# A change to a kernel

A Trainium2 kernel in Tile. Each change is traced through the code before it is run; then its result is given, and at the end why.

## The inputs

From the reference program:

~~~python
D_MODEL = 1024
BATCH = 1
SEQ = 512
DEPTH = 2
HGRN_HEADS = 4
HGRN_DK = D_MODEL // (2 * HGRN_HEADS)
HGRN_DV = D_MODEL // (2 * HGRN_HEADS)
RET_HEADS = 4
RET_DK = D_MODEL // (2 * RET_HEADS)
RET_DV = D_MODEL // (2 * RET_HEADS)
LIN_CHUNK = 64
EVEN_COLS = [HGRN_HEADS * HGRN_DK, HGRN_HEADS * HGRN_DK, HGRN_HEADS * HGRN_DV, HGRN_HEADS * HGRN_DV,
             RET_HEADS * RET_DK, RET_HEADS * RET_DK, RET_HEADS * RET_DV, RET_HEADS * RET_DV]
EVEN_MIX_OUT = HGRN_HEADS * HGRN_DV + RET_HEADS * RET_DV
NSA_HD = 64
NSA_HEADS = D_MODEL // NSA_HD
NSA_KV_GROUPS = 2
CMP_BLOCK = 32
CMP_STRIDE = 16
SLC_BLOCK = 64
SLC_TOPN = 16
WINDOW = 512
Q_BLOCK = 128
KVW = NSA_KV_GROUPS * NSA_HD
ODD_COLS = [NSA_HEADS * NSA_HD, KVW, KVW, KVW, KVW, KVW, KVW, 3 * NSA_HEADS]
FFN_HIDDEN = ((8 * D_MODEL // 3 + 255) // 256) * 256
N_EVEN = (DEPTH + 1) // 2
N_ODD = DEPTH // 2
RMS_EPS = 1e-6
NEG_INF = -1e30
FORCE_SCORE = 1e9
kernel_name = "hgrn2_retention_nsa_hybrid"
def setup_inputs(seed: int = 0) -> dict:
    key = jax.random.key(seed)
    ks = jax.random.split(key, 20)
    f32 = jnp.float32
    w = lambda k, shape, fan_in: jax.random.normal(k, shape, f32) * (fan_in ** -0.5)
    gain = lambda k, shape: 1.0 + 0.02 * jax.random.normal(k, shape, f32)
    even_in = sum(EVEN_COLS)
    odd_in = sum(ODD_COLS)
    return {
        'x': jax.random.normal(ks[0], (BATCH, SEQ, D_MODEL), f32),
        'mix_norm': gain(ks[1], (DEPTH, D_MODEL)),
        'ffn_norm': gain(ks[2], (DEPTH, D_MODEL)),
        'final_norm': gain(ks[3], (D_MODEL,)),
        'even_w_in': w(ks[4], (N_EVEN, D_MODEL, even_in), D_MODEL),
        'hgrn_lower_bounds': 0.1 * jax.random.normal(ks[5], (N_EVEN + 1, HGRN_HEADS * HGRN_DK), f32),
        'hgrn_out_norm': gain(ks[6], (N_EVEN, HGRN_DV)),
        'ret_out_norm': gain(ks[7], (N_EVEN, RET_DV)),
        'even_w_out': w(ks[8], (N_EVEN, EVEN_MIX_OUT, D_MODEL), EVEN_MIX_OUT),
        'odd_w_in': w(ks[9], (N_ODD, D_MODEL, odd_in), D_MODEL),
        'cmp_pos_k': 0.1 * jax.random.normal(ks[10], (N_ODD, CMP_BLOCK, NSA_HD), f32),
        'cmp_pos_v': 0.1 * jax.random.normal(ks[11], (N_ODD, CMP_BLOCK, NSA_HD), f32),
        'cmp_w1_k': w(ks[12], (N_ODD, CMP_BLOCK * NSA_HD, NSA_HD), CMP_BLOCK * NSA_HD),
        'cmp_w2_k': w(ks[13], (N_ODD, NSA_HD, NSA_HD), NSA_HD),
        'cmp_w1_v': w(ks[14], (N_ODD, CMP_BLOCK * NSA_HD, NSA_HD), CMP_BLOCK * NSA_HD),
        'cmp_w2_v': w(ks[15], (N_ODD, NSA_HD, NSA_HD), NSA_HD),
        'odd_w_out': w(ks[16], (N_ODD, NSA_HEADS * NSA_HD, D_MODEL), NSA_HEADS * NSA_HD),
        'ffn_w_gate_up': w(ks[17], (DEPTH, D_MODEL, 2 * FFN_HIDDEN), D_MODEL),
        'ffn_w_down': w(ks[18], (DEPTH, FFN_HIDDEN, D_MODEL), FFN_HIDDEN),
    }
def setup_inputs(seed=0):
    import zlib
    import numpy as np
    out = dict(_drawn_inputs(seed))
    spreads = {}
    factors = {'ffn_norm': 2.953,
     'final_norm': 9.016,
     'hgrn_lower_bounds': 8.0,
     'hgrn_out_norm': 6.027,
     'ret_out_norm': 6.029,
     'cmp_pos_k': 64.0,
     'cmp_pos_v': 8.0,
     'cmp_w1_k': 7.149,
     'cmp_w2_k': 7.677}
    for name, (base, spread) in spreads.items():
        noise = np.random.default_rng([zlib.crc32(name.encode()), seed]).standard_normal(out[name].shape)
        drawn = base * np.exp(spread * noise) if base else spread * noise
        out[name] = __import__('jax').numpy.asarray(drawn.astype(out[name].dtype))
    for name, factor in factors.items():
        out[name] = (out[name] * factor).astype(out[name].dtype)
    return out
~~~

## The kernel

This version passes the check below.

~~~python
import math
from collections import deque
import numpy as np
import concourse.bacc as bacc
import concourse.bass as bass
import concourse.tile as tile
from concourse import mybir
from concourse.bass_utils import run_bass_kernel_spmd
F32 = mybir.dt.float32
F32R = mybir.dt.float32r
U8 = mybir.dt.uint8
AF = mybir.ActivationFunctionType
ALU = mybir.AluOpType
AX = mybir.AxisListType
PSUM = bass.MemoryType.PSUM
P = 128
T = 512
D = 1024
KD = D // P
FH = 2816
NF = FH // P
GROUPS = (8, 7, 7)
WN = 1024
WS = 512
WB = 8
NT = T // P
EPS = 1e-6
NEG = -1e30
NHEAD = 16
XB = 8
QB = 10
PB = 3
SB = 3
RB = 3
LEVELS = (16, 8, 4, 2, 1)
C_GAIN = 0
C_LB = 40
C_HN = 48
C_RN = 49
C_POS = 50
C_VALID = 82
C_N = 83
class Core:
    def __init__(self, tc, io, dbg=None):
        self.tc, self.nc, self.io, self.dbg = tc, tc.nc, io, dbg
    def weight(self, ap, pool=False):
        nc = self.nc
        n = ap.shape[1]
        raw = self.wp.tile([P, WN], F32, tag="raw", name="raw", bufs=RB)
        nc.sync.dma_start(raw[:, :n], ap)
        out = []
        for o in range(0, n, WS):
            m = min(WS, n - o)
            wh = self.wp.tile([P, WS], F32R, tag="wh", name="wh", bufs=WB)
            wl = self.wp.tile([P, WS], F32R, tag="wl", name="wl", bufs=WB)
            nc.scalar.copy(wh[:, :m], raw[:, o:o + m])
            (nc.gpsimd if pool else nc.vector).tensor_tensor(wl[:, :m], raw[:, o:o + m], wh.bitcast(F32)[:, :m],
                                                             ALU.subtract)
            out.append((wh, wl))
        return out
    def mm3(self, ps, ah, al, bh, bl, start, stop):
        mm = self.nc.tensor.matmul
        mm(ps, ah, bh, start=start, stop=False)
        mm(ps, ah, bl, start=False, stop=False)
        return mm(ps, al, bh, start=False, stop=stop)
    def dense_t(self, ps, w, xs):
        n = len(xs)
        for k, (xh, xl) in enumerate(xs):
            wh, wl = w[k * P // WS]
            c = slice(k * P % WS, k * P % WS + P)
            self.mm3(ps, wh[:, c], wl[:, c], xh, xl, k == 0, k == n - 1)
    def norm_tile(self, k, h, gain, acc):
        nc = self.nc
        g = self.par[:, C_GAIN + 8 * gain + k:C_GAIN + 8 * gain + k + 1]
        xh = self.sp.tile([P, T], F32R, tag="xh", name="xh", bufs=XB)
        xl = self.sp.tile([P, T], F32R, tag="xl", name="xl", bufs=XB)
        nc.scalar.activation(xh, h, AF.Identity, scale=g)
        nc.vector.scalar_tensor_tensor(xl, h, g, xh.bitcast(F32), ALU.mult, ALU.subtract)
        self.square(k, h, acc)
        return xh, xl
    def square(self, k, h, acc):
        nc = self.nc
        if k == 0:
            nc.scalar.activation(acc, h, AF.Square)
        else:
            sq = self.sp.tile([P, T], F32, tag="tmp", name="sq", bufs=2)
            nc.scalar.activation(sq, h, AF.Square)
            nc.vector.tensor_tensor(acc, acc, sq, ALU.add)
    def rstd(self, ps, n, out):
        nc = self.nc
        t = self.sp.tile([P, T], F32, tag="tmp", name="rt", bufs=2)
        nc.scalar.activation(t, ps, AF.Ln, bias=self.eps, scale=1.0 / n)
        nc.scalar.activation(out, t, AF.Exp, scale=-0.5)
        nc.vector.scalar_tensor_tensor(t, out, -0.5 / n, out, ALU.mult, ALU.mult)
        nc.vector.scalar_tensor_tensor(t, ps, n * EPS, t, ALU.add, ALU.mult)
        nc.vector.scalar_tensor_tensor(out, t, 1.5, out, ALU.add, ALU.mult)
    def row_rstd(self, acc, psp):
        nc = self.nc
        ps = psp.tile([P, T], F32, tag="mm", name="ps_n")
        nc.tensor.matmul(ps, self.ones, acc, start=True, stop=True)
        r = self.sp.tile([P, T], F32, tag="rstd", name="rstd", bufs=1)
        self.rstd(ps, D, r)
        return r
    def token_rstd(self, r, psp):
        nc = self.nc
        ps = psp.tile([P, T], F32, tag="mm", name="ps_rt")
        for t in range(NT):
            nc.tensor.transpose(ps[:, t * P:(t + 1) * P], r[:, t * P:(t + 1) * P], self.ident)
        rt = self.sp.tile([P, NT], F32, tag="rtok", name="rtok", bufs=2)
        nc.vector.tensor_copy(rt, ps.rearrange("p (t c) -> p t c", c=P)[:, :, 0])
        return rt
    def sigmoid(self, out, z, e):
        nc = self.nc
        nc.vector.tensor_scalar(e, z, -44.0, None, ALU.max)
        nc.scalar.activation(e, e, AF.Exp, scale=-1.0)
        nc.scalar.activation(e, e, AF.Ln, bias=1.0)
        nc.vector.scalar_tensor_tensor(e, z, -1.0, e, ALU.mult, ALU.max)
        nc.scalar.activation(out, e, AF.Exp, scale=-1.0)
    def run(self):
        tc, nc, io = self.tc, self.nc, self.io
        with tc.tile_pool(name="sp", bufs=1) as sp, tc.tile_pool(name="wp", bufs=1) as wp, \
                tc.tile_pool(name="ps", bufs=2, space=PSUM) as psp:
            self.sp, self.wp, self.psp = sp, wp, psp
            self.par = sp.tile([P, C_N], F32, name="par")
            self.ident = sp.tile([P, P], F32, name="ident")
            self.ones = sp.tile([P, P], F32, name="ones")
            self.eps = sp.tile([P, 1], F32, name="eps")
            nc.scalar.preload_act_table_set("natural_log_exp_and_others")
            nc.vector.memset(self.ones, 1.0)
            nc.vector.memset(self.eps, EPS)
            nc.scalar.dma_start(self.par, io["par"])
            h = []
            for k in range(KD):
                t = sp.tile([P, T], F32, tag="h", name="h", bufs=KD)
                (nc.scalar if k % 2 else nc.sync).dma_start(t, io["x"][k])
                h.append(t)
            nc.scalar.dma_start(self.ident, io["ident"])
            self.h = h
            acc = sp.tile([P, T], F32, tag="acc", name="acc", bufs=1)
            xs = [self.norm_tile(k, h[k], 0, acc) for k in range(KD)]
            xs, acc = self.even(xs, acc)
            xs, acc = self.ffn(xs, acc, 0, 2)
            xs, acc = self.odd(xs, acc)
            self.ffn(xs, acc, 1, None)
    def residual(self, m, ps, gain, acc):
        nc = self.nc
        nc.vector.tensor_tensor(self.h[m], ps, self.h[m], ALU.add)
        if gain is None:
            self.square(m, self.h[m], acc)
            return None
        return self.norm_tile(m, self.h[m], gain, acc)
    def ffn(self, xs, acc, layer, next_gain):
        tc, nc, io, sp = self.tc, self.nc, self.io, self.sp
        with tc.tile_pool(name="fs", bufs=1) as fs, tc.tile_pool(name="fps", bufs=6, space=PSUM) as fps:
            r = None
            for half, size in enumerate(GROUPS):
                hid = []
                last = half == len(GROUPS) - 1
                for i in range(size):
                    j = sum(GROUPS[:half]) + i
                    pg = fps.tile([P, T], F32, tag="gu", name="pg")
                    self.dense_t(pg, self.weight(io["gu"][layer, 2 * j]), xs)
                    pu = fps.tile([P, T], F32, tag="gu", name="pu")
                    self.dense_t(pu, self.weight(io["gu"][layer, 2 * j + 1]), xs)
                    if r is None:
                        r = self.row_rstd(acc, self.psp)
                    g = fs.tile([P, T], F32, tag="g", name="g", bufs=2)
                    s = fs.tile([P, T], F32, tag="s", name="s", bufs=2)
                    hh = fs.tile([P, T], F32R, tag="hh", name="hh", bufs=11)
                    hl = fs.tile([P, T], F32R, tag="hl", name="hl", bufs=11)
                    nc.vector.tensor_tensor(g, pg, r, ALU.mult)
                    nc.scalar.activation(s, g, AF.Silu)
                    nc.vector.tensor_tensor(g, pu, r, ALU.mult)
                    nc.vector.tensor_tensor(g, s, g, ALU.mult)
                    nc.scalar.copy(hh, g)
                    nc.vector.tensor_tensor(hl, g, hh.bitcast(F32), ALU.subtract)
                    hid.append((hh, hl))
                out = []
                if last:
                    tc.keep_in_program_order(nc.scalar.preload_act_table_set("natural_log_exp_and_others"))
                    acc = sp.tile([P, T], F32, tag="acc", name="acc", bufs=1)
                for m in range(KD):
                    ps = self.psp.tile([P, T], F32, tag="mm", name="ps_d")
                    self.dense_t(ps, self.weight(io["dn"][layer, m, :, P * (j + 1 - size):P * (j + 1)]), hid)
                    if last:
                        out.append(self.residual(m, ps, next_gain, acc))
                    else:
                        nc.vector.tensor_tensor(self.h[m], ps, self.h[m], ALU.add)
            if next_gain is None:
                r = self.row_rstd(acc, self.psp)
                for m in range(KD):
                    o = fs.tile([P, T], F32, tag="g" if m % 2 else "s", name="o", bufs=2)
                    g = self.par[:, C_GAIN + 32 + m:C_GAIN + 33 + m]
                    nc.vector.scalar_tensor_tensor(o, self.h[m], g, r, ALU.mult, ALU.mult)
                    nc.sync.dma_start(io["out"][m], o)
            return out, acc
    def even(self, xs, acc):
        tc, nc, io, sp, psp = self.tc, self.nc, self.io, self.sp, self.psp
        with tc.tile_pool(name="es", bufs=1) as es, tc.tile_pool(name="eps", bufs=2, space=PSUM) as ep:
            self.es, self.ep = es, ep
            masks = es.tile([P, len(LEVELS) + 1, P], U8, name="masks")
            scan = es.tile([P, T], F32, name="scan")
            nc.scalar.dma_start(scan, io["scan"])
            for i in range(2):
                m = self.etile("dec", 2)
                nc.scalar.dma_start(m[:, :3 * P], io["masks"][:, 3 * P * i:3 * P * (i + 1)])
                nc.vector.tensor_copy(masks[:, 3 * i:3 * i + 3], m[:, :3 * P].rearrange("p (l c) -> p l c", c=P))
            self.masks, self.scan = masks, scan
            lb = es.tile([P, 4], F32, name="lb")
            oml = es.tile([P, 4], F32, name="oml")
            noml = es.tile([P, 4], F32, name="noml")
            b0 = self.par[:, C_LB:C_LB + 4]
            b1 = self.par[:, C_LB + 4:C_LB + 8]
            nc.vector.tensor_tensor(lb, b0, b1, ALU.max)
            nc.vector.tensor_tensor(oml, b1, lb, ALU.subtract)
            nc.vector.tensor_tensor(lb, b0, lb, ALU.subtract)
            nc.scalar.activation(oml, oml, AF.Exp)
            nc.scalar.activation(lb, lb, AF.Exp)
            nc.vector.tensor_tensor(oml, oml, lb, ALU.add)
            nc.vector.reciprocal(oml, oml)
            nc.vector.tensor_tensor(lb, lb, oml, ALU.mult)
            nc.vector.tensor_scalar(oml, lb, -1.0, 1.0, ALU.mult, ALU.add)
            nc.vector.tensor_scalar(noml, oml, -1.0, None, ALU.mult)
            self.lb, self.oml, self.noml = lb, oml, noml
            st = {}
            wq = {"h": deque(), "r": deque()}
            def advance(which, n):
                work = wq[which]
                while n and work:
                    try:
                        next(work[0])
                        n -= 1
                    except StopIteration:
                        work.popleft()
            def proj(col):
                ps = psp.tile([P, T], F32, tag="mm", name="ps_e")
                self.dense_t(ps, self.weight(io["ein"][col]), xs)
                return ps
            ps = proj(4)
            r = self.row_rstd(acc, psp)
            rt = self.token_rstd(r, psp)
            self.r = r
            def values(src, name):
                v = es.tile([P, NT, T], F32, name=name)
                pss = [psp.tile([P, T], F32, tag="mm", name="ps_v") if t < 2 else
                       ep.tile([P, T], F32, tag="lv", name="ps_v") for t in range(NT)]
                for c in range(4):
                    w = self.weight(src[c])
                    for t in range(NT):
                        tok = slice(t * P, (t + 1) * P)
                        for i in range(2):
                            k = 2 * c + i
                            xh, xl = xs[k]
                            self.mm3(pss[t], xh[:, tok], xl[:, tok], *w[i], k == 0, k == 7)
                for t in range(NT):
                    nc.scalar.activation(v[:, t], pss[t], AF.Identity, scale=rt[:, t:t + 1])
                return v
            def rqk(name, col):
                t = es.tile([P, T], F32, tag=name, name=name, bufs=2)
                nc.vector.tensor_tensor(t, proj(col), r, ALU.mult)
                return t
            self.hgrn_f(0, ps, st)
            for item in ("q0", "V", "f1", "q1", "g0", "f2", "q2", "g1", "f3", "q3", "W", "k0", "g2", "r0", "g4", "g3", "k1",
                         "r1", "g5", "k2", "r2", "g6", "k3", "r3", "g7"):
                op, i = item[0], int(item[1:] or 0)
                if op == "f":
                    self.hgrn_f(i, proj(4 + i), st)
                elif op == "q":
                    self.hgrn_q(i, proj(i), st)
                    if i:
                        wq["h"].append(self.hgrn(i, st))
                elif op == "V":
                    st["hv"] = values(io["ehv"], "hv")
                    wq["h"].append(self.hgrn(0, st))
                elif op == "W":
                    st["rv"] = values(io["erv"], "rv")
                elif op == "g":
                    self.gate(i, proj(12 + i if i < 4 else 24 + i), st)
                elif op == "k":
                    st["rk", i] = rqk("rk", 20 + i)
                elif op == "r":
                    st["rq", i] = rqk("rq", 16 + i)
                    wq["r"].append(self.retention(i, st))
                advance("h", 8 if op in "VW" else 4)
                advance("r", 2)
            advance("h", 1000)
            advance("r", 1000)
            outs = []
            for i in range(8):
                oh = sp.tile([P, T], F32R, tag="xh", name="oh", bufs=XB)
                ol = sp.tile([P, T], F32R, tag="xl", name="ol", bufs=XB)
                nc.scalar.copy(oh, st["gate", i])
                nc.vector.tensor_tensor(ol, st["gate", i], oh.bitcast(F32), ALU.subtract)
                outs.append((oh, ol))
            acc2 = sp.tile([P, T], F32, tag="acc", name="acc", bufs=1)
            res = []
            for m in range(KD):
                ps = psp.tile([P, T], F32, tag="mm", name="ps_eo")
                self.dense_t(ps, self.weight(io["eout"][m]), outs)
                res.append(self.residual(m, ps, 1, acc2))
            return res, acc2
    def etile(self, tag, bufs, dt=F32):
        return self.es.tile([P, T], dt, tag=tag, name=tag, bufs=bufs)
    def hgrn_f(self, hd, ps, st):
        nc = self.nc
        col = slice(hd, hd + 1)
        z = self.etile("z", 2)
        e = self.etile("e", 2)
        k = self.etile("hk", 3)
        c = self.etile("hc", 3)
        nc.vector.tensor_tensor(z, ps, self.r, ALU.mult)
        self.sigmoid(z, z, e)
        nc.scalar.activation(e, z, AF.Ln, bias=self.lb[:, col], scale=self.oml[:, col])
        nc.vector.tensor_scalar(k, z, self.noml[:, col], self.oml[:, col], ALU.mult, ALU.add)
        nc.vector.tensor_tensor_scan(c, self.scan, e, 0.0, ALU.mult, ALU.add)
        st["k", hd], st["c", hd] = k, c
    def hgrn_q(self, hd, ps, st):
        nc = self.nc
        z = self.etile("z", 2)
        e = self.etile("e", 2)
        q = self.etile("hq", 3)
        nc.vector.tensor_tensor(q, ps, self.r, ALU.mult)
        self.sigmoid(z, q, e)
        nc.vector.tensor_tensor(q, q, z, ALU.mult)
        st["q", hd] = q
    def gate(self, idx, ps, st):
        nc = self.nc
        z = self.etile("z", 2)
        e = self.etile("e", 2)
        g = self.etile("gate", 8)
        nc.vector.tensor_tensor(g, ps, self.r, ALU.mult)
        self.sigmoid(z, g, e)
        nc.vector.tensor_tensor(g, g, z, ALU.mult)
        st["gate", idx] = g
    def hgrn(self, hd, st):
        nc, es, ep = self.nc, self.es, self.ep
        mm = nc.tensor.matmul
        q, k, c = st["q", hd], st["k", hd], st["c", hd]
        at = [es.tile([P, T - P * b], F32, tag=f"at{b}", name="at", bufs=2) for b in range(NT)]
        for b in range(NT):
            nc.gpsimd.memset(at[b][:, :P], 0.0)
        yield
        def level(s):
            z = self.etile("zz", 2)
            e = self.etile("ee", 2)
            v4 = lambda a: a.rearrange("p (n two s) -> p n two s", two=2, s=s)
            c4, e4, z4 = v4(c), v4(e), v4(z)
            n = T // (2 * s)
            mid = c4[:, :, 0, s - 1:s].broadcast_to([P, n, s])
            nc.vector.tensor_tensor(e4[:, :, 0], mid, c4[:, :, 0], ALU.subtract)
            nc.vector.tensor_tensor(e4[:, :, 1], c4[:, :, 1], mid, ALU.subtract)
            nc.scalar.activation(e, e, AF.Exp)
            nc.vector.tensor_tensor(z4[:, :, 0], e4[:, :, 0], v4(k)[:, :, 0], ALU.mult)
            nc.vector.tensor_tensor(z4[:, :, 1], e4[:, :, 1], v4(q)[:, :, 1], ALU.mult)
            return z
        for s in (64, 32):
            z = level(s)
            yield
            ps = ep.tile([P, T], F32, tag="lv", name="ps_l")
            for b in range(NT):
                for u in range(0, P, 2 * s):
                    o = b * P + u
                    mm(ps[u:u + s, b * P + u + s:b * P + u + 2 * s], z[:, o:o + s], z[:, o + s:o + 2 * s],
                       start=True, stop=True)
            for b in range(NT):
                for u in range(0, P, 2 * s):
                    nc.vector.tensor_copy(at[b][u:u + s, u + s:u + 2 * s],
                                          ps[u:u + s, b * P + u + s:b * P + u + 2 * s])
            yield
        for i, s in enumerate(LEVELS + (0,)):
            if s:
                z = level(s)
                yield
            ps = ep.tile([P, T], F32, tag="lv", name="ps_l")
            for b in range(NT):
                o = slice(b * P, (b + 1) * P)
                if s:
                    mm(ps[:, o], z[:, o], z[:, o], start=True, stop=True)
                else:
                    mm(ps[:, o], k[:, o], q[:, o], start=True, stop=True)
            for b in range(NT):
                nc.vector.copy_predicated(at[b][:, :P], self.masks[:, i], ps[:, b * P:(b + 1) * P])
            yield
        c3 = c.rearrange("p (t s) -> p t s", s=P)
        e = self.etile("ee", 2)
        kr = self.etile("zz", 2)
        qp = self.etile("qp", 1)
        g = es.tile([P, NT], F32, tag="g", name="g", bufs=2)
        last = c3[:, :, P - 1:P].broadcast_to([P, NT, P])
        nc.vector.tensor_tensor(e.rearrange("p (t s) -> p t s", s=P), last, c3, ALU.subtract)
        nc.scalar.activation(e, e, AF.Exp)
        nc.vector.tensor_tensor(kr, e, k, ALU.mult)
        nc.scalar.activation(qp, c, AF.Exp)
        nc.vector.tensor_tensor(qp, qp, q, ALU.mult)
        nc.scalar.activation(g, c3[:, :, P - 1], AF.Exp)
        q2 = self.etile("qp2", 1)
        t2, t3 = slice(2 * P, 3 * P), slice(3 * P, 4 * P)
        nc.vector.tensor_scalar(q2[:, t2], qp[:, t2], g[:, 1:2], None, ALU.mult)
        nc.vector.tensor_scalar(q2[:, :P], qp[:, t3], g[:, 2:3], None, ALU.mult)
        nc.vector.tensor_scalar(q2[:, t3], q2[:, :P], g[:, 1:2], None, ALU.mult)
        yield
        for b in range(NT - 1):
            ps = ep.tile([P, T], F32, tag="lv", name="ps_i")
            kk = kr[:, b * P:(b + 1) * P]
            if b == 0:
                mm(ps[:, :P], kk, qp[:, P:2 * P], start=True, stop=True)
                mm(ps[:, P:3 * P], kk, q2[:, 2 * P:], start=True, stop=True)
            elif b == 1:
                mm(ps[:, :P], kk, qp[:, t2], start=True, stop=True)
                mm(ps[:, P:2 * P], kk, q2[:, :P], start=True, stop=True)
            else:
                mm(ps[:, :P], kk, qp[:, t3], start=True, stop=True)
            nc.scalar.copy(at[b][:, P:], ps[:, :T - P * (b + 1)])
        yield
        yield from self.head_out(hd, at, st["hv"], hd, C_HN, st)
    def retention(self, hd, st):
        nc, es, ep = self.nc, self.es, self.ep
        q, k = st["rq", hd], st["rk", hd]
        at = []
        dec = self.etile("dec", 2)
        nc.sync.dma_start(dec, self.io["dec"][hd])
        for b in range(NT):
            n = T - P * b
            ps = ep.tile([P, T], F32, tag="lv", name="ps_r")
            nc.tensor.matmul(ps[:, :n], k[:, b * P:(b + 1) * P], q[:, b * P:], start=True, stop=True)
            a = es.tile([P, n], F32, tag=f"at{b}", name="at", bufs=2)
            nc.vector.tensor_tensor(a, ps[:, :n], dec[:, :n], ALU.mult)
            at.append(a)
            yield
        yield from self.head_out(4 + hd, at, st["rv"], hd, C_RN, st)
    def head_out(self, idx, at, v, hd, gain, st):
        nc, es, ep = self.nc, self.es, self.ep
        po = ep.tile([P, T], F32, tag="po", name="po")
        for b in range(NT):
            nc.tensor.matmul(po[:, b * P:], v[:, b, hd * P:(hd + 1) * P], at[b], start=b == 0, stop=b == NT - 1)
        sq = self.etile("e", 2)
        nc.scalar.activation(sq, po, AF.Square)
        pn = ep.tile([P, T], F32, tag="pn", name="pn")
        nc.tensor.matmul(pn, self.ones, sq, start=True, stop=True)
        rr = self.etile("rr", 1)
        self.rstd(pn, P, rr)
        o = self.etile("ot", 1)
        nc.vector.tensor_tensor(o, po, rr, ALU.mult)
        z = st["gate", idx]
        nc.vector.scalar_tensor_tensor(z, o, self.par[:, gain:gain + 1], z, ALU.mult, ALU.mult)
        yield
    def odd(self, xs, acc):
        tc, nc, io, sp, psp = self.tc, self.nc, self.io, self.sp, self.psp
        with tc.tile_pool(name="os", bufs=1) as os_, tc.tile_pool(name="ops", bufs=2, space=PSUM) as op:
            self.os, self.op = os_, op
            vt = {}
            for br in "sw":
                for p in "hl":
                    t = os_.tile([P, NT, 192], F32R, name=f"v{br}{p}")
                    nc.gpsimd.memset(t.bitcast(F32)[:, :, 64:128], 0.0)
                    vt[br, p] = t
            kc = os_.tile([P, 64], F32, name="kc")
            nc.gpsimd.memset(kc, 0.0)
            vc = {p: os_.tile([P, P], F32R, name=f"vc{p}") for p in "hl"}
            for p in "hl":
                nc.gpsimd.memset(vc[p].bitcast(F32), 0.0)
            kk = [tuple(os_.tile([P, 2, T], F32R, name=f"k{p}{g}") for p in "hl") for g in range(2)]
            v3 = os_.tile([P, 2, 192], F32, name="v3")
            nc.gpsimd.memset(v3[:, :, 64:128], 0.0)
            gates = os_.tile([P, NT, 48], F32, name="gates")
            g3 = gates.rearrange("p t (h b) -> p t h b", b=3)
            def proj(col):
                ps = psp.tile([P, T], F32, tag="mm", name="ps_o") if col > 2 else \
                    op.tile([P, T], F32, tag="S", name="ps_o", bufs=3)
                self.dense_t(ps, self.weight(io["oin"][col], col > 5), xs)
                return ps
            with tc.tile_pool(name="oe", bufs=1) as oe:
                self.oe = oe
                w1 = [oe.tile([P, 8, P], F32, tag="w1", name="w1", bufs=2) for _ in range(2)]
                w2 = oe.tile([64, 2, 64], F32, name="w2")
                for i in range(2):
                    nc.scalar.dma_start(w1[i], io["w1"][i])
                nc.scalar.dma_start(w2, io["w2"])
                r = rt = None
                for col, name in ((0, "ck"), (1, "cv"), (2, "s"), (3, "w")):
                    ps = proj(col)
                    if r is None:
                        r = self.row_rstd(acc, psp)
                        rt = self.token_rstd(r, psp)
                    z = oe.tile([P, T], F32, tag="z", name="z", bufs=3)
                    nc.vector.tensor_tensor(z, ps, r, ALU.mult)
                    if name[0] == "c":
                        self.compress(name == "cv", z, w1[col], w2, kc, vc)
                    else:
                        for g in range(2):
                            self.keys(z, g, *[a[:, int(name == "w")] for a in kk[g]])
                pss = [psp.tile([P, T], F32, tag="mm", name="ps_v") if t < 2 else
                       op.tile([P, T], F32, tag="S", name="ps_v", bufs=3) for t in range(NT)]
                for k in range(KD):
                    (wh, wl), = self.weight(io["otok"][k])
                    xh, xl = xs[k]
                    for t in range(NT):
                        tok = slice(t * P, (t + 1) * P)
                        self.mm3(pss[t][:, :304], xh[:, tok], xl[:, tok], wh[:, :304], wl[:, :304], k == 0, k == 7)
                vv = lambda a: a.rearrange("p (g d) -> p g d", d=64)
                for t in range(NT):
                    v = oe.tile([P, 304], F32, tag="vz", name="vz", bufs=2)
                    nc.scalar.activation(v, pss[t][:, :304], AF.Identity, scale=rt[:, t:t + 1])
                    for i, br in enumerate("sw"):
                        src = vv(v[:, i * P:(i + 1) * P])
                        vh, vl = vt[br, "h"][:, t], vt[br, "l"][:, t]
                        nc.scalar.copy(vv(vh)[:, 0::2], src)
                        nc.vector.tensor_tensor(vv(vl)[:, 0::2], src, vv(vh.bitcast(F32))[:, 0::2], ALU.subtract)
                        if t == NT - 1:
                            nc.vector.tensor_copy(vv(v3[:, i])[:, 0::2], src)
                    nc.vector.tensor_copy(gates[:, t], v[:, 256:304])
                ge = oe.tile([P, NT, 48], F32, name="ge")
                self.sigmoid(gates, gates, ge)
                nc.vector.tensor_scalar(g3[:, 0, :, 0], g3[:, 0, :, 0], self.par[:, C_VALID:C_VALID + 1], None, ALU.mult)
            with tc.tile_pool(name="ol", bufs=1) as ol_:
                self.ol = ol_
                qz = []
                def query_tile(pr):
                    ps = proj(4 + pr)
                    z = ol_.tile([P, T], F32, tag="qz", name="qz", bufs=QB)
                    nc.vector.scalar_tensor_tensor(z, ps, 0.125, r, ALU.mult, ALU.mult)
                    qz.append(z)
                for pr in range(2):
                    query_tile(pr)
                outs = []
                later = deque()
                def values(pr, g, probs, st):
                    if g == 0:
                        st["po"] = op.tile([P, T], F32, tag="po", name="po", bufs=1)
                        c = slice(64 * (pr % 2), 64 * (pr % 2) + 64)
                        pch, pcl = st["cmp"]
                        self.mm3(st["po"], vc["h"][c], vc["l"][c], pch[c], pcl[c], True, False)
                    po = st["po"]
                    yield from self.head_values(probs, vt, v3, 64 * g, po, g == 1)
                    if g == 1:
                        o = ol_.tile([P, T], F32, tag="qz", name="o", bufs=QB)
                        nc.scalar.copy(o, po)
                        outs.append(o)
                st = {}
                for pr in range(8):
                    if pr % 2 == 0:
                        st = {"cmp": self.cmp_probs(pr // 2, qz, kc, gates)}
                    for g in range(2):
                        hd = g * 8 + pr
                        q = self.query(qz[pr], g)
                        bias = ol_.tile([P, T], F32, tag="bias", name="bias", bufs=2)
                        nc.sync.dma_start(bias, io["bias"][hd])
                        probs = {}
                        prev = values(*later.popleft()) if later else iter(())
                        for _ in self.head_probs(q, kk[g], bias, g3[:, :, hd, 1:3], probs):
                            next(prev, None)
                            next(prev, None)
                        for _ in prev:
                            pass
                        later.append((pr, g, probs, st))
                        if g == 0 and pr + 2 < 8:
                            query_tile(pr + 2)
                for _ in values(*later.popleft()):
                    pass
                for i, o in enumerate(outs):
                    oh = sp.tile([P, T], F32R, tag="xh", name="oh", bufs=XB)
                    ol = sp.tile([P, T], F32R, tag="xl", name="ol", bufs=XB)
                    nc.scalar.copy(oh, o)
                    nc.vector.tensor_tensor(ol, o, oh.bitcast(F32), ALU.subtract)
                    outs[i] = (oh, ol)
            acc2 = sp.tile([P, T], F32, tag="acc", name="acc", bufs=1)
            res = []
            for m in range(KD):
                ps = psp.tile([P, T], F32, tag="mm", name="ps_oo")
                self.dense_t(ps, self.weight(io["oout"][m]), outs)
                res.append(self.residual(m, ps, 3, acc2))
            return res, acc2
    def keys(self, z, g, kh, kl):
        nc = self.nc
        own = slice(g * 64, (g + 1) * 64)
        for o in (slice(0, 64), slice(64, P)):
            nc.scalar.copy(kh[o], z[own])
        for o in (slice(0, 64), slice(64, P)):
            nc.vector.tensor_tensor(kl[o], z[own], kh.bitcast(F32)[own], ALU.subtract)
    def query(self, z, g):
        nc = self.nc
        q = self.ol.tile([P, T], F32R, tag="q", name="q", bufs=3)
        own, other = slice(g * 64, g * 64 + 64), slice(64 - g * 64, P - g * 64)
        nc.scalar.copy(q[own], z[own])
        nc.gpsimd.tensor_tensor(q[other], z[own], q.bitcast(F32)[own], ALU.subtract)
        return q
    def compress(self, is_v, z, w1, w2, kc, vc):
        nc, os_, op = self.nc, self.oe, self.op
        i = int(is_v)
        x = os_.tile([P, 8, 66], F32, tag="cx", name="cx", bufs=1)
        for g in range(2):
            for par in range(2):
                src = z[g * 64:(g + 1) * 64].rearrange("p (c m q) -> p m q c", m=8, q=2)[:, :, par]
                nc.vector.tensor_copy(x[par * 64:(par + 1) * 64, :, g * 32:(g + 1) * 32], src)
        nc.vector.tensor_copy(x[:, :, 64:66], self.par[:, C_POS + 16 * i:C_POS + 16 * i + 16].rearrange(
            "p (m two) -> p m two", two=2))
        ps = op.tile([P, T], F32, tag="S", name="ps_c", bufs=3)
        for m in range(8):
            nc.tensor.matmul(ps[:, :66], w1[:, m], x[:, m], start=m == 0, stop=m == 7)
        hi = os_.tile([64, 66], F32, tag="chi", name="chi", bufs=2)
        pc = os_.tile([64, 1], F32, tag="cpc", name="cpc", bufs=2)
        u = os_.tile([64, 2, 31], F32, tag="cu", name="cu", bufs=2)
        e = os_.tile([64, 2, 31], F32, tag="ce", name="ce", bufs=2)
        s = os_.tile([64, 2, 31], F32, tag="cs", name="cs", bufs=2)
        nc.scalar.copy(hi, ps[64:, :66])
        nc.vector.tensor_tensor(pc, ps[:64, 64:65], hi[:, 65:66], ALU.add)
        nc.vector.scalar_tensor_tensor(u, ps[:64, :64].rearrange("p (g c) -> p g c", c=32)[:, :, :31], pc,
                                       hi[:, :64].rearrange("p (g c) -> p g c", c=32)[:, :, 1:], ALU.add, ALU.add)
        self.sigmoid(s, u, e)
        nc.vector.tensor_tensor(u, u, s, ALU.mult)
        ps2 = op.tile([P, T], F32, tag="S", name="ps_c2", bufs=3)
        if not is_v:
            nc.tensor.matmul(ps2[:64, :62], w2[:, 0], u.rearrange("p g c -> p (g c)"), start=True, stop=True)
            nc.vector.tensor_copy(kc[:64, :31], ps2[:64, :31])
            nc.vector.tensor_copy(kc[64:, 32:63], ps2[:64, 31:62])
            return
        for g in range(2):
            nc.tensor.matmul(ps2[:31, g * 64:(g + 1) * 64], u[:, g], w2[:, 1], start=True, stop=True)
        v = os_.tile([31, P], F32, tag="cvv", name="cvv", bufs=1)
        vh = os_.tile([31, P], F32R, tag="cvh", name="cvh", bufs=1)
        vl = os_.tile([31, P], F32R, tag="cvl", name="cvl", bufs=1)
        nc.vector.tensor_copy(v, ps2[:31, :P])
        nc.scalar.copy(vh, v)
        nc.vector.tensor_tensor(vl, v, vh.bitcast(F32), ALU.subtract)
        for j in range(4):
            g = slice(64 * (j % 2), 64 * (j % 2) + 64)
            nc.vector.tensor_copy(vc["h"][32 * j:32 * j + 31, g], vh.bitcast(F32)[:, g])
            nc.vector.tensor_copy(vc["l"][32 * j:32 * j + 31, g], vl.bitcast(F32)[:, g])
    def cmp_probs(self, quad, qz, kc, gates):
        nc, os_, op = self.nc, self.ol, self.op
        ps = op.tile([P, T], F32, tag="S", name="ps_cs", bufs=3)
        for t in range(NT):
            for j in range(2):
                nc.tensor.matmul(ps[:, t * P + j * 64:t * P + j * 64 + 64], qz[2 * quad + j][:, t * P:(t + 1) * P], kc,
                                 start=True, stop=True)
        s = os_.tile([P, T], F32, tag="cs4", name="cs4", bufs=1)
        m = os_.tile([P, 16], F32, tag="cm", name="cm", bufs=2)
        w = os_.tile([P, 16], F32, tag="cw", name="cw", bufs=2)
        v3 = lambda a: a.rearrange("p (n c) -> p n c", c=32)
        bc = lambda a: a.unsqueeze(2).broadcast_to([P, 16, 32])
        cb = os_.tile([P, T], F32, tag="cb", name="cb", bufs=1)
        nc.sync.dma_start(cb, self.io["cbias"][quad])
        nc.vector.tensor_tensor(s, ps, cb, ALU.add)
        nc.vector.tensor_reduce(m, v3(s), AX.X, ALU.max)
        nc.vector.tensor_tensor(v3(s), v3(s), bc(m), ALU.subtract)
        nc.scalar.activation(s, s, AF.Exp)
        nc.vector.tensor_reduce(w, v3(s), AX.X, ALU.add)
        nc.vector.reciprocal(w, w)
        gv = gates.rearrange("p t (g r b) -> p t r g b", g=2, b=3)[:, :, 2 * quad:2 * quad + 2, :, 0]
        nc.vector.tensor_tensor(w.rearrange("p (t r g) -> p t r g", t=NT, r=2),
                                w.rearrange("p (t r g) -> p t r g", t=NT, r=2), gv, ALU.mult)
        nc.vector.tensor_tensor(v3(s), v3(s), bc(w), ALU.mult)
        pt = op.tile([P, T], F32, tag="pt", name="pt_c")
        for t in range(NT):
            nc.tensor.transpose(pt[:, t * P:(t + 1) * P], s[:, t * P:(t + 1) * P], self.ident)
        ph = os_.tile([P, T], F32R, tag="pch", name="pch", bufs=1)
        pl = os_.tile([P, T], F32R, tag="pcl", name="pcl", bufs=1)
        nc.scalar.copy(ph, pt)
        nc.vector.tensor_tensor(pl, pt, ph.bitcast(F32), ALU.subtract)
        return ph, pl
    def head_probs(self, q, k, bias, gate, pr):
        nc, os_, op = self.nc, self.ol, self.op
        kh, kl = k
        mx = os_.tile([P, NT, 2], F32, tag="mx", name="mx", bufs=3)
        sm = os_.tile([P, NT, 2], F32, tag="sm", name="sm", bufs=3)
        def scores(t, br):
            n = P * (t + 1)
            qq = q[:, t * P:(t + 1) * P]
            ps = op.tile([P, T], F32, tag="S", name="ps_s", bufs=SB)
            dst = ps[:, :len(br) * n].rearrange("p (b k) -> p b k", b=len(br))
            ks = slice(br[0], br[-1] + 1)
            nc.tensor.matmul(dst, qq, kh[:, ks, :n], start=True, stop=False)
            nc.tensor.matmul(dst, qq, kl[:, ks, :n], start=False, stop=True)
            for b in br:
                p = os_.tile([P, n], F32, tag=f"p{t}", name="p", bufs=PB)
                m = mx[:, t, b:b + 1]
                nc.vector.tensor_tensor_reduce(p, dst[:, b - br[0]], bias[:, T - n:], -1.0, 3e38, ALU.add, ALU.min, m)
                nc.scalar.activation(p, p, AF.Exp, bias=m, scale=-1.0, accum_out=sm[:, t, b:b + 1])
                pr[b, t] = p
        def scale(b):
            nc.vector.reciprocal(sm[:, :, b], sm[:, :, b])
            nc.vector.tensor_tensor(sm[:, :, b], sm[:, :, b], gate[:, :, b], ALU.mult)
            for t in range(NT):
                nc.gpsimd.tensor_scalar(pr[b, t], pr[b, t], sm[:, t, b:b + 1], 1.0, ALU.mult, ALU.mult)
        scores(0, (0, 1))
        scores(1, (0, 1))
        yield
        scores(2, (0,))
        scores(3, (0,))
        scale(0)
        yield
        scores(2, (1,))
        scores(3, (1,))
        yield
        scale(1)
        yield
    def head_values(self, pr, vt, v3, off, po, last):
        nc, os_, op = self.nc, self.ol, self.op
        for b, br in enumerate("sw"):
            vh, vl = vt[br, "h"], vt[br, "l"]
            vs = slice(off, off + P)
            pt = None
            for c in range(NT):
                n = T - P * c
                if c < 3:
                    pt = op.tile([P, T], F32, tag="pt", name="pt")
                    o = 0
                else:
                    o = 2 * P
                for t in range(c, NT):
                    nc.tensor.transpose(pt[:, o + (t - c) * P:o + (t - c + 1) * P], pr[b, t][:, c * P:(c + 1) * P],
                                        self.ident)
                if c < 3:
                    ph = os_.tile([P, n], F32R, tag=f"ph{c}", name="ph", bufs=2)
                    pl = os_.tile([P, n], F32R, tag=f"pl{c}", name="pl", bufs=2)
                    nc.scalar.copy(ph, pt[:, :n])
                    nc.vector.tensor_tensor(pl, pt[:, :n], ph.bitcast(F32), ALU.subtract)
                    self.mm3(po[:, c * P:], vh[:, c, vs], vl[:, c, vs], ph, pl, False, False)
                else:
                    pf = os_.tile([P, n], F32, tag="pf", name="pf", bufs=2)
                    nc.scalar.copy(pf, pt[:, o:o + n])
                    nc.tensor.matmul(po[:, c * P:], v3[:, b, vs], pf, start=False, stop=last and b == 1)
                yield
def _cols(w):
    k, m = w.shape
    return w.reshape(k // P, P, m // P, P).transpose(2, 1, 0, 3).reshape(m // P, P, k)
def _rows(w, per):
    k, n = w.shape
    return w.reshape(k // (P * per), per, P, n).transpose(0, 2, 1, 3).reshape(k // (P * per), P, per * n)
def _tiles(v):
    return v.reshape(-1, P).T
def _arrays(i):
    f = np.float32
    a = {k: np.asarray(v) for k, v in i.items()}
    out = {}
    out["x"] = a["x"][0].T.reshape(KD, P, T)
    ein = a["even_w_in"][0]
    out["ein"] = _cols(ein)
    out["ehv"] = _rows(ein[:, 1024:1536], 2)
    out["erv"] = _rows(ein[:, 3072:3584], 2)
    out["eout"] = _cols(a["even_w_out"][0])
    gu = a["ffn_w_gate_up"].reshape(2, D, 2, NF, P).transpose(0, 1, 3, 2, 4).reshape(2, D, 2 * FH)
    out["gu"] = np.stack([_cols(gu[l]) for l in range(2)])
    out["dn"] = np.stack([_cols(w) for w in a["ffn_w_down"]])
    oin = a["odd_w_in"][0]
    wq = oin[:, :1024].reshape(D, 2, 8, 64).transpose(0, 2, 1, 3).reshape(D, 1024)
    c = lambda s, n=128: oin[:, s:s + n]
    out["oin"] = _cols(np.concatenate([c(1024), c(1152), c(1280), c(1536), wq], 1))
    out["otok"] = _rows(np.concatenate([c(1408), c(1664), c(1792, 48)], 1), 1)
    wo = a["odd_w_out"][0].reshape(2, 8, 64, D).transpose(1, 0, 2, 3).reshape(1024, D)
    out["oout"] = _cols(wo)
    def w1(w):
        w = w.reshape(2, 8, 2, 64, 64)
        return w.transpose(2, 3, 1, 0, 4).reshape(P, 8, P)
    out["w1"] = np.stack([w1(a["cmp_w1_k"][0]), w1(a["cmp_w1_v"][0])])
    out["w2"] = np.stack([a["cmp_w2_k"][0], a["cmp_w2_v"][0]], 1)
    pos = lambda p: p.reshape(2, 8, 2, 64).transpose(2, 3, 1, 0).reshape(P, 16)
    valid = (np.arange(P) >= 31).astype(f)[:, None]
    gains = [a["mix_norm"][0], a["ffn_norm"][0], a["mix_norm"][1], a["ffn_norm"][1], a["final_norm"]]
    out["par"] = np.concatenate(
        [_tiles(g) for g in gains] + [_tiles(a["hgrn_lower_bounds"].reshape(-1)),
                                      a["hgrn_out_norm"].T, a["ret_out_norm"].T,
                                      pos(a["cmp_pos_k"][0]), pos(a["cmp_pos_v"][0]), valid], 1)
    out["ident"] = np.eye(P, dtype=f)
    out["scan"] = np.tile((np.arange(T) % P != 0).astype(f), (P, 1))
    j, q = np.arange(P)[:, None], np.arange(P)[None, :]
    ms = []
    for s in LEVELS:
        ms.append((j // (2 * s) == q // (2 * s)) & (j % (2 * s) < s) & (q % (2 * s) >= s))
    ms.append(j == q)
    out["masks"] = np.stack(ms, 1).reshape(P, -1).astype(f)
    lg = np.log(1.0 - np.exp2(-5.0 - np.arange(4)))
    rel = np.arange(T)[None, :] - np.arange(P)[:, None]
    out["dec"] = np.stack([np.where(rel >= 0, np.exp(np.maximum(rel, 0) * g), 0.0) * P ** -0.5 for g in lg]).astype(f)
    slopes = np.exp2(-8.0 * np.arange(1, NHEAD + 1) / NHEAD)
    dist = np.arange(P)[:, None] + 384 - np.arange(T)[None, :]
    out["bias"] = np.stack([np.where(dist >= 0, -s * dist, NEG) for s in slopes]).astype(f)
    t = (np.arange(P)[:, None] + P * np.arange(NT)[None, :])[:, :, None]
    end = 16 * np.arange(32) + 31
    dc = (t - end[None, None, :])
    ok = (dc >= 0) & (np.arange(32) < 31)
    cb = np.zeros((P, 4, NT, 2, 2, 32))
    for quad in range(4):
        for r in range(2):
            for g in range(2):
                cb[:, quad, :, r, g] = np.where(ok, -slopes[g * 8 + 2 * quad + r] * dc, NEG)
    out["cbias"] = cb.reshape(P, 4, T).transpose(1, 0, 2).astype(f)
    return {k: np.ascontiguousarray(v) for k, v in out.items()}
def kernel(**inputs):
    arrays = _arrays(inputs)
    nc = bacc.Bacc("TRN2", target_bir_lowering=False, num_devices=1)
    io = {k: nc.dram_tensor(f"in_{k}", v.shape, mybir.dt.from_np(v.dtype), kind="ExternalInput").ap()
          for k, v in arrays.items()}
    io["out"] = nc.dram_tensor("out", (KD, P, T), F32, kind="ExternalOutput").ap()
    with tile.TileContext(nc, schedule_with_timeline_sim=True) as tc:
        Core(tc, io).run()
    res = run_bass_kernel_spmd(nc, [{f"in_{k}": v for k, v in arrays.items()}], core_ids=[0])
    o = np.asarray(res.results[0]["out"])
    return np.ascontiguousarray(o.reshape(D, T).T).reshape(1, T, D)
~~~

## The check

Each version is built for the chip and then run in the instruction-level simulator with its race detector on. The run must end, and the outputs must be finite and agree with the reference within bounds. A version can fail by a data race, a semaphore race, a deadlock, NaN or inf, wrong values, a read of memory that it has not written, or a refusal by the build. The simulator fills memory that was never written with NaN and refuses most reads of bytes that still belong to an earlier tile. Tile gives a tile its slot at its first write; tiles of one tag take their slots in the order in which the code first writes them, while other ready work may be reordered; a deadlock over slots is found when the kernel is built.

## Change 1, to the kernel above

~~~diff
--- before.py
+++ after.py
@@ -43,6 +43,7 @@
 class Core:
     def __init__(self, tc, io, dbg=None):
         self.tc, self.nc, self.io, self.dbg = tc, tc.nc, io, dbg
+        self.turn = 1
     def weight(self, ap, pool=False):
         nc = self.nc
         n = ap.shape[1]
@@ -58,6 +59,8 @@
                                                              ALU.subtract)
             out.append((wh, wl))
         return out
+    def bank(self, i, name):
+        return self.psp.tile([P, T], F32, tag=f"m{i % 2}", name=name, bufs=1)
     def mm3(self, ps, ah, al, bh, bl, start, stop):
         mm = self.nc.tensor.matmul
         mm(ps, ah, bh, start=start, stop=False)
@@ -96,14 +99,14 @@
         nc.vector.scalar_tensor_tensor(out, t, 1.5, out, ALU.add, ALU.mult)
     def row_rstd(self, acc, psp):
         nc = self.nc
-        ps = psp.tile([P, T], F32, tag="mm", name="ps_n")
+        ps = self.bank(1, "ps_n")
         nc.tensor.matmul(ps, self.ones, acc, start=True, stop=True)
         r = self.sp.tile([P, T], F32, tag="rstd", name="rstd", bufs=1)
         self.rstd(ps, D, r)
         return r
     def token_rstd(self, r, psp):
         nc = self.nc
-        ps = psp.tile([P, T], F32, tag="mm", name="ps_rt")
+        ps = self.bank(1, "ps_rt")
         for t in range(NT):
             nc.tensor.transpose(ps[:, t * P:(t + 1) * P], r[:, t * P:(t + 1) * P], self.ident)
         rt = self.sp.tile([P, NT], F32, tag="rtok", name="rtok", bufs=2)
@@ -180,7 +183,7 @@
                     tc.keep_in_program_order(nc.scalar.preload_act_table_set("natural_log_exp_and_others"))
                     acc = sp.tile([P, T], F32, tag="acc", name="acc", bufs=1)
                 for m in range(KD):
-                    ps = self.psp.tile([P, T], F32, tag="mm", name="ps_d")
+                    ps = self.bank(m, "ps_d")
                     self.dense_t(ps, self.weight(io["dn"][layer, m, :, P * (j + 1 - size):P * (j + 1)]), hid)
                     if last:
                         out.append(self.residual(m, ps, next_gain, acc))
@@ -233,7 +236,8 @@
                     except StopIteration:
                         work.popleft()
             def proj(col):
-                ps = psp.tile([P, T], F32, tag="mm", name="ps_e")
+                self.turn ^= 1
+                ps = self.bank(self.turn, "ps_e")
                 self.dense_t(ps, self.weight(io["ein"][col]), xs)
                 return ps
             ps = proj(4)
@@ -242,7 +246,7 @@
             self.r = r
             def values(src, name):
                 v = es.tile([P, NT, T], F32, name=name)
-                pss = [psp.tile([P, T], F32, tag="mm", name="ps_v") if t < 2 else
+                pss = [self.bank(t, "ps_v") if t < 2 else
                        ep.tile([P, T], F32, tag="lv", name="ps_v") for t in range(NT)]
                 for c in range(4):
                     w = self.weight(src[c])
@@ -295,7 +299,7 @@
             acc2 = sp.tile([P, T], F32, tag="acc", name="acc", bufs=1)
             res = []
             for m in range(KD):
-                ps = psp.tile([P, T], F32, tag="mm", name="ps_eo")
+                ps = self.bank(m, "ps_eo")
                 self.dense_t(ps, self.weight(io["eout"][m]), outs)
                 res.append(self.residual(m, ps, 1, acc2))
             return res, acc2
@@ -465,7 +469,7 @@
             gates = os_.tile([P, NT, 48], F32, name="gates")
             g3 = gates.rearrange("p t (h b) -> p t h b", b=3)
             def proj(col):
-                ps = psp.tile([P, T], F32, tag="mm", name="ps_o") if col > 2 else \
+                ps = self.bank(0, "ps_o") if col > 2 else \
                     op.tile([P, T], F32, tag="S", name="ps_o", bufs=3)
                 self.dense_t(ps, self.weight(io["oin"][col], col > 5), xs)
                 return ps
@@ -489,7 +493,7 @@
                     else:
                         for g in range(2):
                             self.keys(z, g, *[a[:, int(name == "w")] for a in kk[g]])
-                pss = [psp.tile([P, T], F32, tag="mm", name="ps_v") if t < 2 else
+                pss = [self.bank(t, "ps_v") if t < 2 else
                        op.tile([P, T], F32, tag="S", name="ps_v", bufs=3) for t in range(NT)]
                 for k in range(KD):
                     (wh, wl), = self.weight(io["otok"][k])
@@ -566,8 +570,13 @@
             acc2 = sp.tile([P, T], F32, tag="acc", name="acc", bufs=1)
             res = []
             for m in range(KD):
-                ps = psp.tile([P, T], F32, tag="mm", name="ps_oo")
-                self.dense_t(ps, self.weight(io["oout"][m]), outs)
+                ps = self.bank(m, "ps_oo")
+                w = self.weight(io["oout"][m])
+                if m == 1:
+                    with tc.issue_after(self.last):
+                        self.dense_t(ps, w, outs)
+                else:
+                    self.dense_t(ps, w, outs)
                 res.append(self.residual(m, ps, 3, acc2))
             return res, acc2
     def keys(self, z, g, kh, kl):
@@ -666,7 +675,7 @@
         def scores(t, br):
             n = P * (t + 1)
             qq = q[:, t * P:(t + 1) * P]
-            ps = op.tile([P, T], F32, tag="S", name="ps_s", bufs=SB)
+            ps = self.bank(1, "ps_s") if t == 1 else op.tile([P, T], F32, tag="S", name="ps_s", bufs=SB)
             dst = ps[:, :len(br) * n].rearrange("p (b k) -> p b k", b=len(br))
             ks = slice(br[0], br[-1] + 1)
             nc.tensor.matmul(dst, qq, kh[:, ks, :n], start=True, stop=False)
@@ -719,7 +728,8 @@
                 else:
                     pf = os_.tile([P, n], F32, tag="pf", name="pf", bufs=2)
                     nc.scalar.copy(pf, pt[:, o:o + n])
-                    nc.tensor.matmul(po[:, c * P:], v3[:, b, vs], pf, start=False, stop=last and b == 1)
+                    self.last = nc.tensor.matmul(po[:, c * P:], v3[:, b, vs], pf, start=False,
+                                                 stop=last and b == 1).ins
                 yield
 def _cols(w):
     k, m = w.shape
~~~

### Trace

1. Hunks in diff order.
 - `__init__`: `self.turn = 1`.
 - New `bank(i, name)`: psp tile `[P, T]` F32, tag `m0` or `m1`, `bufs=1`.
 - `row_rstd`, `token_rstd`: tag `mm` becomes `m1`.
 - `ffn`: `ps_d` goes to `m{m%2}`.
 - even `proj`: `turn ^= 1`, then that bank. `values`: `pss[0]`, `pss[1]` go to m0, m1. `eout`: m parity.
 - odd `proj`: cols above 2 go to m0. `pss` 0 and 1 go to m0, m1. `oout`: m parity, weight hoisted out, m == 1 traced inside `tc.issue_after(self.last)`.
 - `scores`: t == 1 moves from tag `S` to m1.
 - `head_values`: `self.last` keeps `.ins` of the `pf` matmul.

2. PSUM space. A `[P, 512]` F32 tile is 2048 bytes, one bank. No `tag="mm"` remains in psp, so psp holds m0 + m1 = 2 banks. Even: 2 + lv 2 + po 2 + pn 2 = 8. FFN: 2 + gu 6 = 8. Odd: 2 + S 3 + po 1 + pt 2 = 8. The 8 banks of the Trainium skill's PSUM page are exactly filled.

3. New names. Is each bound before its first read? `self.psp` is set at the top of `run`, before any `bank`. `self.turn` is set in `__init__`, and the closure's `self.turn ^= 1` is an attribute update, so no local-binding problem. `self.last` is first bound in `head_values`. All sixteen heads' `values` have run before `oout`, the last by `for _ in values(*later.popleft()): pass`. Its value is then the pr 7, g 1, b 1, c 3 matmul.

4. Even, first trips. `proj(4)` makes turn 0, m0, which stays live until `hgrn_f(0, ps, st)`. Between, `row_rstd` and `token_rstd` take m1 in turn. Could the second wait on the first for ever? `ps_n` is last read by `scalar_tensor_tensor(t, ps, n * EPS, ...)`, before `r` is complete, and the transposes read `r`. So m1 is free by then, and neither needs m0. `rt` is copied out by `tensor_copy`, freeing m1.

5. Even, loop. q0: turn 1, m1. V: m0 needs f0's evacuation (`tensor_tensor(z, ps, self.r, ...)`), and m1 needs q0's (`tensor_tensor(q, ps, ...)`); both are traced earlier. f1: m0; q1: m1; g0: m0; f2: m1; q2: m0. W takes m0 and m1 whatever turn says; its predecessors q3 and f3 are already evacuated in code order. Every psp tile is evacuated by one instruction traced straight after its matmuls.

6. Does such an evacuation need a slot freed only by later code? `hq` has 3 slots: q3 needs hgrn(0)'s last read of q. hgrn(0) is advanced 8 at V, then 4 each at f1, q1, g0, giving 20 steps, about its whole length, before q3 is reached. `rk` and `rq` have 2: k2 needs retention(0) over; it has five yields and gets 2 at each of r0, g4, g3. `gate` has 8 tiles for 8 slots. The generator therefore exists in code before the demand. Fixed parity closes no cycle here.

7. `eout` and `oout` residuals. For m = 0 in m0, `tensor_tensor(self.h[m], ps, self.h[m], ALU.add)` alone reads ps. The following `norm_tile` writes `xh`, whose eight slots hold `oh`, released only by the m = 7 matmuls. Does this hold m0? No: the bank is released by the add. m = 2 can take m0, m = 3 m1, up to m = 7, and only then do the `xh` writes proceed; those writes do not gate any PSUM tile. The adds and weight splits are separate ready work that can pass the waiting writes.

8. FFN. First `row_rstd` uses m1 after the preceding m = 7 tile in m1, whose add is traced already. `ps_d` m = 0..7 alternates in all three groups. The closing `row_rstd` follows m = 7 in m1 and needs `acc`, which needs `self.h[7]`, written by the add that frees m1. Consistent.

9. Odd prologue. Cols 0 to 2 use S; the rstd pair uses m1; col 3 uses m0, evacuated into `z`. Then pss[0] m0, pss[1] m1, two S tiles; all four are read by the `activation(v, pss[t]...)` calls. `query_tile(0)` and `(1)` both use m0, one slot. The second waits for `scalar_tensor_tensor(z, ps, 0.125, r, ...)` of the first, whose qz slot is free (10 slots). Later queries z2..z7 also only wait on the prior z write. That costs overlap, not progress.

10. `scores(1)` on m1. n = 256 and two branches: 512 columns, the whole bank, and both `kh` and `kl` matmuls write the same region with `start=True` first. Width of the read `dst[:, b - br[0]]` is unchanged. The reads free m1 only once `p1` for b = 0 and 1 is written. `p1` has PB = 3 slots, 2 per head, so head h+1's second p1 waits for head h's `pr[0, 1]`, released by the c = 0 and c = 1 transposes, traced after this `scores(1)`. Could those transposes need m1? They use `pt`, `ph`, `pl`, `po`, `vt`; none is in psp or S. Their slots hang on earlier heads' values. So m1 is freed by work that does not need m1, and S, previously holding this tile, has one tenant fewer. Next user of m1 is the following head's `scores(1)`, then `oout` m = 1.

11. `issue_after`. The block contains only `dense_t`, which traces matmuls on the tensor engine; `w` is split before the block, so no DMA, scalar or vector work is tied. Edges point from m = 1 matmuls to `self.last`. Does `self.last` depend on any of them? It reads `pf`, `v3` and `po`, with probabilities from the last head; m = 1 writes m1, whose earlier tenant (last `scores(1)`) precedes `self.last` anyway. Weight slots: proj(11) is earlier in wh order than `oout`, and m = 0..3 fill eight wh slots without the last head needing any. No cycle. m = 1 also needs `outs[7]`, which depends on the final `po`, so the edge restricts only its early k.

12. Races and stale data. Tile supplies the semaphores and waits on slot reuse, and no two live tiles share a bank. The moved matmuls open every group with `start=True`, clearing the bank's written bits, as the Trainium skill describes; `token_rstd`'s four transposes accumulate nothing. The printed code does not show what the `.ins` attribute holds; it is taken as the instruction the call wants.

13. Weighing. Arithmetic and operands are unchanged; only bank assignment and one ordering edge differ. The riskiest access is `scores(1)` on m1 with p1 slots freed by later-traced transposes. It is closed by `pt = op.tile([P, T], F32, tag="pt", ...)`, which takes that work off m1. The residual risk is a slot deadlock through an unseen scheduling detail. The forecast is a pass.

Verdict before the run: it passes the check (chance of passing: 86 in 100).

### Result

The version passed the check.

## Why change 1 passed

A near version deadlocked:

~~~text
DeadlockException: Deadlock detected!
Tile at_1157 (needed by I-1161, InstMemset from kernel.py::345) is waiting for a slot of tag 'at0' of pool 'es' (bufs=2); all of that tag's slots are held by at_426, at_745.
Tile at_1158 (needed by I-1162, InstMemset from kernel.py::345) is waiting for a slot of tag 'at1' of pool 'es' (bufs=2); all of that tag's slots are held by at_427, at_746.
Tile at_1159 (needed by I-1163, InstMemset from kernel.py::345) is waiting for a slot of tag 'at2' of pool 'es' (bufs=2); all of that tag's slots are held by at_428, at_747.
[cut]
~~~

From that version to this one:

~~~diff
--- before.py
+++ after.py
@@ -44,5 +44,5 @@
     def __init__(self, tc, io, dbg=None):
         self.tc, self.nc, self.io, self.dbg = tc, tc.nc, io, dbg
-        self.turn = 0
+        self.turn = 1
     def weight(self, ap, pool=False):
         nc = self.nc
~~~

The fragile place is the start of `even`. `ps = proj(4)` is read only by `hgrn_f(0, ps, st)`, through `nc.vector.tensor_tensor(z, ps, self.r, ALU.mult)`. That `r` comes from `row_rstd`, which now takes `bank(1, "ps_n")`, tag `m1` with `bufs=1`. So the tile of `proj(4)` must not sit in `m1`. With `self.turn = 1`, `self.turn ^= 1` gives 0 and the tile takes `m0`; `ps_n` and then `ps_rt` use `m1` in turn, and neither waits on `m0`.

The near version's single differing line, `self.turn = 0`, puts `proj(4)` in `m1`. Then `ps_n` waits for the slot, the slot waits for the read in `hgrn_f`, and the read waits for `r`, which needs `ps_n`. The rule is from the code and Tile's slot order: one slot, first written in code order.

The message does not name `m1`. It shows `at0`, `at1` and `at2` held by two earlier sets while a third memset waits, and is cut. Likely those are later victims: `nc.gpsimd.memset(at[b][:, :P], 0.0)` needs no projection, so it runs ahead until two sets hold the slots, whose readers never run.

In the kernel before the change, tag `mm` had two slots, so `ps_n` could take the other one.

On a chip. No chip run of this version is shown, and a pass in the simulator leaves that open.

The trace in hindsight. The forecast was right, and step 4 decided it: turn 0, `m0` held until `hgrn_f`, the two rstd tiles in `m1`. The near run confirms that this parity matters.

Step 5 is false in "Every psp tile is evacuated by one instruction traced straight after its matmuls." The `proj(4)` tile is read only after `row_rstd` and `token_rstd` are traced, and `ps_n` has two readers, the `AF.Ln` activation and `scalar_tensor_tensor(t, ps, n * EPS, ...)`. Step 4 had this order right. Step 9 is also false in "Later queries z2..z7 also only wait on the prior z write": the `o` tiles share tag `qz`, so z6 is its eleventh tile for ten slots, and the writes of z6 and z7 also wait for a slot that an earlier tile releases. The readers of those earlier tiles are traced before them, so no cycle follows.

Step 13 put the main risk at `scores(1)`; the failure shown lies in the first projection. The pass settles the doubt over slot deadlock for this build. Step 12 assumed what `.ins` holds; the build accepted it.

To carry over. When a rotating two-slot PSUM tag is split into fixed one-slot tags, follow the first tile that stays live across a helper using the same pool, and check that the helper's fixed bank is not the one that tile holds, from the initial value of the turn counter.
